# A change to a kernel

A Trainium2 kernel in raw Bass for eight cores. Each change is traced through the code before it is run; then its result is given, and at the end why.

## The inputs

From the reference program:

~~~python
D_MODEL = 2048
BATCH = 1
SEQ = 8192
DEPTH = 1
DEC_BATCH = 4
DEC_SEQ = 2048
HEAD_DIM = 128
N_HEADS_A = 8
N_KV_A = 2
N_HEADS_B = 8
D_A = N_HEADS_A * HEAD_DIM
D_KV_A = N_KV_A * HEAD_DIM
D_B = N_HEADS_B * HEAD_DIM
D_MIX = D_A + D_B
D_IN = D_A + 2 * D_KV_A + D_A + 4 * D_B
N_META = 16
GRID_W = 64
WIN_R_MAX = 8
WIN_C = 16
Q_BLOCK = 128
ROPE_THETA = 10000.0
EPS = 1e-6
def setup_inputs(seed: int = 0) -> dict:
    key = jax.random.key(seed)
    ks = jax.random.split(key, 12)
    f32 = jnp.float32
    return {
        "x_prompt": jax.random.normal(ks[0], (BATCH, SEQ, D_MODEL), f32),
        "x_sample": jax.random.normal(ks[1], (DEC_BATCH, DEC_SEQ, D_MODEL), f32),
        "meta_tokens": jax.random.normal(ks[2], (N_META, D_MODEL), f32),
        "norm_w": 1.0 + 0.02 * jax.random.normal(ks[3], (DEPTH, D_MODEL), f32),
        "w_in": jax.random.normal(ks[4], (DEPTH, D_MODEL, D_IN), f32) * D_MODEL ** -0.5,
        "q_norm_a": 1.0 + 0.02 * jax.random.normal(ks[5], (DEPTH, HEAD_DIM), f32),
        "k_norm_a": 1.0 + 0.02 * jax.random.normal(ks[6], (DEPTH, HEAD_DIM), f32),
        "q_norm_b": 1.0 + 0.02 * jax.random.normal(ks[7], (DEPTH, HEAD_DIM), f32),
        "k_norm_b": 1.0 + 0.02 * jax.random.normal(ks[8], (DEPTH, HEAD_DIM), f32),
        "rpb": 0.1 * jax.random.normal(ks[9], (DEPTH, N_HEADS_B, 2 * WIN_R_MAX - 1, 2 * WIN_C - 1), f32),
        "w_out": jax.random.normal(ks[10], (DEPTH, D_MIX, D_MODEL), f32) * D_MIX ** -0.5,
    }
~~~

## The kernel

This version passes the check below. Parts that the changes do not touch are left out, as marked.

~~~python
import contextlib
import numpy as np
import concourse.bass as bass
import concourse.mybir as mybir
from concourse.bass_utils import run_bass_kernel_spmd
F32 = mybir.dt.float32
BF16 = mybir.dt.bfloat16
ACT = mybir.ActivationFunctionType
ALU = mybir.AluOpType
AX = mybir.AxisListType
D = 2048
DIN = 6656
HD = 128
NEG = -30000.0
EPS = 1e-6
NCORES = 8
META = 12
G_QA, G_ZA, G_QB, G_KB, G_VB, G_ZB, G_OUT = 0, 6, 10, 14, 18, 22, 26
C_KV = 1024
SEQS = (
    {"tag": "p", "slots": 12, "own": 2, "nk": 64, "cls": (0, 1, 2, 2, 2, 2, 3, 4), "ncls": 5,
     "kts": [list(range(b, b + 5)) for b in range(8)]},
# ... lines 23 to 26 left out
    def __init__(self):
        self.steps, self.cnt, self.n = [], {}, {}
    def num(self, name):
        self.n[name] = self.n.get(name, 0) + 1
        return self.n[name] - 1
    def get(self, name):
        return self.cnt.get(name, 0)
    def add(self, kind, it, **incs):
        s = dict(it)
        s["kind"], s["at"] = kind, dict(self.cnt)
        for name, by in incs.items():
            self.cnt[name] = self.cnt.get(name, 0) + by
        self.steps.append(s)
def pipe(items, stages):
    n = len(items)
    for t in range(n + max(d for d, _ in stages)):
        for d, fn in stages:
            if 0 <= t - d < n:
                fn(items[t - d])
        yield
def make_plan():
    P = Plan()
    groups = []
    for _ in SEQS:
        for hp in range(4):
# ... lines 52 to 54 left out
    def issue():
        if len(loaded) < len(groups):
            i = len(loaded) % 2
            P.add("wl", {"g": groups[len(loaded)], "slot": i}, **{f"dw{i}": 16})
            loaded.append((i, P.get(f"dw{i}")))
    used = [0]
    def next_w(g):
        while len(loaded) < used[0] + 2 and len(loaded) < len(groups):
            issue()
        assert groups[used[0]] == g
        used[0] += 1
        return loaded[used[0] - 1]
    issue()
    xT = {}
    def load(it):
        if it.get("src"):
            it["x"] = P.num("x")
            P.add("load", {**it, "bias_free": free["pr"][0]}, **{f"dxf{it['x'] % 2}": 16})
    def sq(it):
        if it.get("src"):
            P.add("sq", it, xst=3)
    def sc(it):
        if it.get("src"):
            P.add("sc", it, xb=1)
    def tr(it):
        if it.get("src"):
            it["pair"] = P.num("pair") % 2
            P.add("tr", it, xtr=1)
            it["xtr"] = P.get("xtr")
    def trev(it):
        if it.get("src"):
            P.add("trev", {**it, "pfree": it.get("pfree", P.get("proj"))}, **{f"pr{it['pair']}": 1})
            xT[it["slot"]] = (f"pr{it['pair']}", P.get(f"pr{it['pair']}"))
    def pj(it):
        if it.get("first"):
            it["grp"]["w"] = next_w(it["grp"]["g"])
        it["pu"] = P.num("u") % 2
        P.add("pj", {**it, "w": it["grp"]["w"], "xT": xT.get(it.get("slot"))}, proj=1)
        it["proj"] = P.get("proj")
    def ev(it):
        pu = it["pu"]
        if it["what"] == "qk":
            it["k"] = P.num("k")
        if it["what"] == "z":
            P.add("zev", it, **{f"ev{pu}": 1})
        else:
            P.add("ev", it, **{f"ev{pu}": 1})
        it["ev"] = (f"ev{pu}", P.get(f"ev{pu}"))
    def rope(it):
        if it.get("rope"):
            it["r"] = P.num("rope") % 4
            P.add("rope", it, **{f"drope{it['r']}": 16})
            it["rope_at"] = P.get(f"drope{it['r']}")
    def kst(it):
        if it["what"] == "qk":
            P.add("kst", it, qst=4, qp=(4 if it["g"] == 1 else 2) if it.get("rope") else 0)
            it["qst"], it["qp"] = P.get("qst"), P.get("qp")
    def qtok(it):
        if it["what"] == "qk":
            P.add("qtok", it, qr=2 if it["g"] == 0 else 0, qt=1)
    def qtr(it):
        if it["what"] == "qk":
            P.add("qtr", it, ttr=1)
            it["ttr"] = P.get("ttr")
    def qcp(it):
        if it["what"] == "qk":
            P.add("qcp", it, tcp=1)
    def kv(it):
        it["pu"] = P.num("u") % 2
        it["k"] = P.num("k")
        P.add("kv", {**it, "xT": xT[it["slot"]]}, proj=1)
        it["proj"] = P.get("proj")
    def vev(it):
        P.add("vev", it, vev=1)
        it["vev"] = P.get("vev")
    def kev(it):
        P.add("kev", it, **{f"ev{it['pu']}": 1})
        it["ev"] = (f"ev{it['pu']}", P.get(f"ev{it['pu']}"))
    marks = {"out": 0, "aproj": 0}
    free = {"sc": [0, 0], "pv": [0, 0], "xtr": [0, 0], "pr": [(0, 0), (0, 0)]}
    def bproj(seq, hp):
        P.add("ones_b", {"hp": hp, "pv_at": P.get("pv")})
        own, n = seq["own"], seq["slots"]
        items = []
        for name, g, slots in (("KBT", G_KB, list(range(n)) + [META]), ("VBE", G_VB, list(range(n)) + [META]),
                               ("QTB", G_QB, range(own, own + 8)), ("ZGB", G_ZB, range(own, own + 8))):
            grp = {"g": g + hp}
            for i, slot in enumerate(slots):
                items.append({"dst": name, "slot": slot, "grp": grp, "first": i == 0, "hp": hp, "j": i if name[0] in "QZ" else slot,
                              "what": {"K": "qk", "Q": "qk", "V": "v", "Z": "z"}[name[0]], "g": {"K": 3, "Q": 2}.get(name[0], 0) if name[0] in "KQ" else None,
                              "sc_free": free["sc"][hp % 2], "pv_free": free["pv"][hp % 2], "xtr_free": free["xtr"][hp % 2]})
        yield from pipe(items, [(3, qtr), (0, pj), (1, ev), (1, kst), (2, qtok), (3, qcp)])
    def bias(seq, hp):
        P.add("bias", {"hp": hp, "tag": seq["tag"], "ncls": seq["ncls"], "pr": free["pr"][hp % 2], "out": marks["out"]}, **{f"dbias{hp % 2}": 16})
    def battn(seq, hp, gen):
        items = [{"b": b, "hl": hl, "hp": hp, "cls": seq["cls"][b], "kts": [META] + seq["kts"][b], "q": b} for b in range(8) for hl in range(2)]
        ready = {"dbias": P.get(f"dbias{hp % 2}"), "tcp": P.get("tcp"), "z": (P.get("ev0"), P.get("ev1"))}
        pv0 = P.get("pv")
        for n, it in enumerate(items):
            it.update(ready)
            it["pv_free"] = pv0 + max(0, n - 2)
        def bs(it):
            it["pair"] = P.num("pair") % 2
            it["i"] = P.num("b")
            P.add("bs", it, sc=1)
            it["sc"] = P.get("sc")
        def badd(it):
            P.add("badd", it, **{f"pr{it['pair']}": 1})
            it["add"] = (f"pr{it['pair']}", P.get(f"pr{it['pair']}"))
        def bexp(it):
            P.add("bexp", it, bex=1)
            it["bex"] = P.get("bex")
        def bpv(it):
            P.add("bpv", it, pv=1)
            it["pv"] = P.get("pv")
        def bfin(it):
            P.add("bfin", it, rl=1, og=1)
        for _ in pipe(items, [(0, bs), (0, badd), (0, bexp), (1, bpv), (1, bfin)]):
            for _ in range(3):
                next(gen, None)
        free["sc"][hp % 2], free["pv"][hp % 2] = P.get("sc"), P.get("pv")
        free["pr"][hp % 2] = (P.get("pr0"), P.get("pr1"))
        o = {"src": "ZGB", "hp": hp, "pair": P.num("pair") % 2, "pfree": marks["out"]}
        P.add("tr", {**o, "og": P.get("og")}, xtr=1)
        o["xtr"] = P.get("xtr")
        P.add("trev", o, **{f"pr{o['pair']}": 1})
        free["xtr"][hp % 2] = P.get("xtr")
    def kvphase(seq):
        nk = seq["nk"]
        P.add("ones_a", {"pv_at": P.get("pv")})
        items = []
        for t in range(nk + 1):
            it = {"t": t, "np": 128 if t < nk else 16, "what": "qk", "g": 1, "dst": "KAT", "tag": seq["tag"], "rope": (seq["tag"], t)}
            if t == nk:
                it["slot"] = META
# ... lines 190 to 195 left out
            items.append(it)
        yield from pipe(items, [(0, load), (3, tr), (5, vev), (3, trev), (5, kev), (2, rope), (5, kst), (2, sc), (1, sq), (6, qtok),
                                (7, qtr), (7, qcp), (4, kv)])
    def aproj(seq):
        items = []
        for what, g in (("qk", G_QA), ("z", G_ZA)):
            for hp in range(4):
                grp = {"g": g + hp}
                for j in range(8):
                    items.append({"dst": "QTA" if what == "qk" else "ZGA", "slot": seq["own"] + j, "j": j, "grp": grp, "first": j == 0, "hp": hp,
                                  "what": what, "g": 0, "rope": (seq["tag"] + "q", j) if what == "qk" else None})
        yield from pipe(items, [(4, qtr), (0, rope), (0, pj), (1, ev), (3, qtok), (1, kst), (4, qcp)])
    def aattn(seq):
        nk = seq["nk"]
# ... lines 210 to 214 left out
        def score(it):
            it["i"] = P.num("a")
            it["pair"] = P.num("apair") % 3
            P.add("as", it, asc=1)
            it["asc"] = P.get("asc")
            P.add("aexp", it, **{f"pr{it['pair']}": 1})
            it["exp"] = (f"pr{it['pair']}", P.get(f"pr{it['pair']}"))
        def apv(it):
            P.add("apv", it, pv=1)
            if it["end"]:
                P.add("aoev", {**it, "pv": P.get("pv"), "e": P.num("oe") % 2}, oev=1, rl=1, og=1)
# ... lines 226 to 232 left out
    def outproj(seq):
# ... lines 234 to 239 left out
        def xres(it):
            it["y"] = P.num("y") % 4
            P.add("xres", it, **{f"dxr{it['y']}": 16})
            it["xres"] = P.get(f"dxr{it['y']}")
        def yst(it):
            P.add("yst", it, **{f"dout{it['y']}": 16})
        yield from pipe(items, [(4, ev), (4, yst), (0, xres), (3, pj)])
    def norms(seq):
        slots = list(range(seq["slots"])) + ([META] if seq["tag"] == "p" else [])
        items = [{"src": (seq["tag"], s), "slot": s, "pfree": marks["aproj"]} for s in slots]
        yield from pipe(items, [(0, load), (3, tr), (3, trev), (2, sc), (1, sq)])
    for seq in SEQS:
        if seq["tag"] == "p":
# ... lines 253 to 264 left out
        for hp in range(4):
# ... lines 266 to 290 left out
def build_program():
    P = make_plan()
    nc = bass.Bass("TRN2", target_bir_lowering=False)
    es = contextlib.ExitStack()
    def dram(name, shape, kind="ExternalInput", dt=F32):
        return nc.dram_tensor(name, list(shape), dt, kind=kind).ap()
# ... lines 297 to 309 left out
    with es:
        base = (nc.sbuf_base + 63) // 64 * 64
        cursor = [base]
        def place(name, shape, dt, offset=None):
            size = int(np.prod(shape[1:])) * (4 if dt == F32 else 2)
            if offset is None:
                offset = cursor[0]
                cursor[0] += (size + 31) // 32 * 32
            return nc.alloc_sbuf_tensor_at(name, list(shape), dt, offset=offset)
        def area(size):
            cursor[0] += (size + 31) // 32 * 32
            return cursor[0] - (size + 31) // 32 * 32
        identb = place("identb", [128, 128], BF16)
        normw = place("normw", [128, 16], F32)
        gt = place("gt", [128, 4, 128], F32)
        gmx = place("gmx", [128, 8], F32)
        negc = place("negc", [128, 2], F32)
        epst = place("epst", [128, 1], F32)
        st = [place(f"st{i}", [128, 4], F32) for i in range(2)]
        wst = [place(f"wst{i}", [128, 8], F32) for i in range(4)]
        rl = place("rl", [128, 4], F32)
        junk = place("junk", [128, 256], BF16)
        qt = [place(f"qt{i}", [128, 256], BF16) for i in range(2)]
        ws = [place(f"ws{i}", [128, 16, 256], BF16) for i in range(2)]
        xnT = place("xnT", [128, 13, 16, 128], BF16)
        OTB = place("OTB", [128, 8, 1024], BF16)
        o_og = area(16384)
        OGA = place("OGA", [128, 8, 1024], BF16, o_og)
        wkv = place("wkv", [128, 16, 512], BF16, o_og)
        o_x = area(24576)
        xf = [place(f"xf{i}", [128, D], F32, o_x + 8192 * i) for i in range(2)]
        xb = [place(f"xb{i}", [128, D], BF16, o_x + 16384 + 4096 * i) for i in range(2)]
        QTA = place("QTA", [128, 8, 1024], BF16, o_x)
        PT = [place(f"PT{i}", [128, 1024], BF16, o_x + 16384 + 2048 * i) for i in range(3)]
        PTB = [place(f"PTB{i}", [128, 768], BF16, o_x + 16384 + 1536 * i) for i in range(3)]
        o_r = area(66656)
        KAT = place("KAT", [128, 2, 8208], BF16, o_r)
        VAE = place("VAE", [128, 65, 2, 130], BF16, o_r + 32832)
        KBT = [place(f"KBT{i}", [128, 2, 13 * 128], BF16, o_r + 21760 * i) for i in range(2)]
        VBE = [place(f"VBE{i}", [128, 13, 2, 130], BF16, o_r + 21760 * i + 6656) for i in range(2)]
        QTB = [place(f"QTB{i}", [128, 2, 1024], BF16, o_r + 21760 * i + 13440) for i in range(2)]
        ZGB = [place(f"ZGB{i}", [128, 8, 256], BF16, o_r + 21760 * i + 17536) for i in range(2)]
        BIAS = [place("BIAS0", [128, 5, 2, 768], BF16, o_x), place("BIAS1", [128, 5, 2, 768], BF16, o_r + 43520)]
        OTA = place("OTA", [128, 8, 1024], BF16, o_r + 43520)
        rpbt = place("rpbt", [128, 3720], F32, o_r)
        gsqt = place("gsqt", [128, 512], F32, o_r + 14880)
        o_g = area(13312)
        rope_t = [place(f"rope{i}", [128, 2, 128], F32, o_g + 1024 * i) for i in range(4)]
        wxg = [place(f"wxg{i}", [128, 256], F32, o_g + 4096 + 1024 * i) for i in range(2)]
        wt2 = [place(f"wt2{i}", [128, 256], F32, o_g + 6144 + 1024 * i) for i in range(2)]
        wt1 = [place(f"wt1{i}", [128, 256], F32, o_g + 8192 + 1024 * i) for i in range(2)]
        wk = [place(f"wk{i}", [128, 256], F32, o_g + 10240 + 1024 * i) for i in range(3)]
        SB = [place(f"SB{i}", [128, 768], F32, o_g + 3072 * i) for i in range(2)]
        OE = [place(f"OE{i}", [128, 2, 2, 129], F32, o_g + 2112 * i) for i in range(2)]
        xres = [place(f"xres{i}", [128, 256], F32, o_g + 4224 + 1024 * i) for i in range(4)]
        ysb = [place(f"ysb{i}", [128, 256], F32, o_g + 1024 * i) for i in range(4)]
        assert cursor[0] <= nc.sbuf_usable_end, (cursor[0], nc.sbuf_usable_end)
        psA = es.enter_context(nc.psum_tensor("psA", [128, 6, 512], F32))
        psB = es.enter_context(nc.psum_tensor("psB", [128, 2, 512], F32))
        names = ["dc", "dcp", "ini", "iniA", "dwk", "xst", "xb", "xtr", "pr0", "pr1", "pr2", "proj", "ev0", "ev1", "vev", "qst", "qp", "qr",
                 "qt", "ttr", "tcp", "sc", "bex", "pv", "rl", "og", "asc", "oev"]
        names += [f"{n}{i}" for n in ("dxf", "dw", "dbias") for i in range(2)] + [f"{n}{i}" for n in ("drope", "dxr", "dout") for i in range(4)]
        sem = {n: es.enter_context(nc.semaphore(n)) for n in names}
        class Engine:
            def __init__(self, e):
                self.e, self.passed = e, {}
            def wait_ge(self, name, value):
                if value > self.passed.get(name, 0):
                    self.passed[name] = value
                    self.e.wait_ge(sem[name], value)
        def proj_bank(pu):
            return psA[:, 5, :] if pu == 0 else psB[:, 0, :]
        def pair_bf(p):
            return psA[:, 2 * p:2 * p + 2, :].bitcast(BF16).rearrange("p a n -> p (a n)")
        def pair_f(p):
            return psA[:, 2 * p:2 * p + 2, :].rearrange("p a n -> p (a n)")
        psT = psB[:, 1, :].bitcast(BF16)
        psOB = psA[:, 4, 0:129]
        def pso(j):
            return psB[:, j // 2, (j % 2) * 256:(j % 2) * 256 + 129]
        def heads(t):
            return t.rearrange("p (h d) -> p h d", h=2)
        def rows(s):
            name, t = s["src"]
            src = {"xall": xall, "rest": xrest, "p": xloc["p"], "s": xloc["s"]}[name]
            return src[t * 128:(t + 1) * 128, :]
        def qk_dst(s):
            if s["dst"] == "KAT":
                return KAT[:, :, s["t"] * 128:s["t"] * 128 + s["np"]]
            j = s["j"]
            if s["dst"] == "QTA":
                return QTA[:, 2 * s["hp"]:2 * s["hp"] + 2, j * 128:(j + 1) * 128]
            return (KBT if s["dst"] == "KBT" else QTB)[s["hp"] % 2][:, :, j * 128:(j + 1) * 128]
        def w_src(g):
            if g < G_OUT:
                return w_in[:, g * 256:(g + 1) * 256].rearrange("(c p) n -> p c n", p=128)
            return w_out[:, (g - G_OUT) * 256:(g - G_OUT + 1) * 256].rearrange("(c p) n -> p c n", p=128)
        def sync_program():
# ... lines 408 to 412 left out
            for s in P.steps:
                at = lambda n: s["at"].get(n, 0)
                kind = s["kind"]
                if kind == "load":
                    i = s["x"] % 2
                    sp.wait_ge("xb", s["x"] - 1)
                    sp.wait_ge("asc", at("asc"))
                    sp.wait_ge("pr0", s["bias_free"][0])
                    sp.wait_ge("pr1", s["bias_free"][1])
                    SP.dma_start(out=xf[i][:], in_=rows(s)).then_inc(sem[f"dxf{i}"], 16)
                elif kind == "rope":
                    r = s["r"]
                    sp.wait_ge("qp", at("qp"))
                    sp.wait_ge("qr", at("qr"))
                    sp.wait_ge("bex", at("bex"))
                    src = ropes[s["rope"][0]][s["rope"][1], :, :, :]
                    SP.dma_start(out=rope_t[r][:], in_=src).then_inc(sem[f"drope{r}"], 16)
                elif kind == "xres":
                    y, j, n = s["y"], s["j"], s["n"]
                    sp.wait_ge("qt", at("qt"))
                    sp.wait_ge("og", at("og"))
                    sp.wait_ge("ev0", at("ev0"))
                    sp.wait_ge("ev1", at("ev1"))
                    src = xloc[s["tag"]][(s["own"] + j) * 128:(s["own"] + j + 1) * 128, n * 256:(n + 1) * 256]
                    SP.dma_start(out=xres[y][:], in_=src).then_inc(sem[f"dxr{y}"], 16)
            for y in range(4):
                sp.wait_ge(f"dout{y}", P.get(f"dout{y}"))
        def pool_program():
            po, POOL = Engine(nc.gpsimd), nc.gpsimd
            POOL.dma_start(out=identb[:], in_=identd[:, :]).then_inc(sem["dcp"], 16)
            for s in P.steps:
# ... lines 444 to 448 left out
                elif kind == "wkv":
                    po.wait_ge("xtr", at("xtr"))
                    POOL.dma_start(out=wkv[:], in_=w_in[:, C_KV:C_KV + 512].rearrange("(c p) n -> p c n", p=128)).then_inc(sem["dwk"], 16)
                elif kind == "bias":
# ... lines 453 to 456 left out
                    po.wait_ge("proj", s["out"])
                    dst = BIAS[hp % 2][:].rearrange("p c h n -> p (c h n)")[:, 0:s["ncls"] * 1536]
                    POOL.dma_start(out=dst, in_=biases[s["tag"]][hp, :, :, :].rearrange("p c n -> p (c n)")).then_inc(sem[f"dbias{hp % 2}"], 16)
                elif kind == "kst" and s.get("rope"):
                    k, b, q0 = s["k"] % 3, s["k"] % 2, at("qp")
                    rt = rope_t[s["r"]]
                    po.wait_ge(*s["ev"])
                    po.wait_ge("qt", s["k"] - 1)
                    po.wait_ge("bex", at("bex"))
                    POOL.tensor_tensor(out=heads(wxg[b][:]), in0=heads(wk[k][:]), in1=gt[:, s["g"], :].unsqueeze(1).broadcast_to([128, 2, 128]),
                                       op=ALU.mult).then_inc(sem["qp"], 1)
                    po.wait_ge("qp", q0 + 1)
                    po.wait_ge(f"drope{s['r']}", s["rope_at"])
# ... lines 470 to 472 left out
                    for hh in range(2):
                        for h2 in range(2):
                            ins = POOL.tensor_tensor(out=ov[:, 2 * hh:2 * hh + 2, h2, :], in0=xv[:, 2 * hh:2 * hh + 2, 1 - h2, :],
                                                     in1=sv[:, :, h2, :], op=ALU.mult)
                    ins.then_inc(sem["qp"], 1)
                    if s["g"] == 1:
                        POOL.tensor_tensor(out=heads(wt1[b][:]), in0=heads(wxg[b][:]), in1=rt[:, 0, :].unsqueeze(1).broadcast_to([128, 2, 128]),
                                           op=ALU.mult).then_inc(sem["qp"], 1)
                        po.wait_ge("qp", q0 + 3)
                        POOL.tensor_tensor(out=wt1[b][:], in0=wt1[b][:], in1=wt2[b][:], op=ALU.add).then_inc(sem["qp"], 1)
        def act_program():
            ac, ACTE = Engine(nc.scalar), nc.scalar
            ac.wait_ge("ini", 5)
            ACTE.activation(out=negc[:], in_=negc[:], func=ACT.Ln, scale=128.0).then_inc(sem["iniA"], 1)
            ac.wait_ge("iniA", 1)
            ACTE.activation(out=negc[:], in_=negc[:], func=ACT.Exp, scale=0.5).then_inc(sem["iniA"], 1)
            ac.wait_ge("ini", N_INI)
            for s in P.steps:
                at = lambda n: s["at"].get(n, 0)
                kind = s["kind"]
                if kind == "sq":
                    x, i = s["x"], s["x"] % 2
                    ac.wait_ge(f"dxf{i}", 16 * (x // 2 + 1))
                    ac.wait_ge("xtr", at("xtr"))
                    ac.wait_ge("pv", at("pv"))
                    ACTE.activation(out=xb[i][:], in_=xf[i][:], func=ACT.Square, accum_out=st[i][:, 0:1]).then_inc(sem["xst"], 1)
                    ac.wait_ge("xst", 3 * x + 1)
                    ACTE.activation(out=st[i][:, 1:2], in_=st[i][:, 0:1], func=ACT.Ln, scale=1.0 / D, bias=epst[:]).then_inc(sem["xst"], 1)
                    ac.wait_ge("xst", 3 * x + 2)
                    ACTE.activation(out=st[i][:, 2:3], in_=st[i][:, 1:2], func=ACT.Exp, scale=-0.5).then_inc(sem["xst"], 1)
                elif kind == "kev":
                    k = s["k"]
                    ac.wait_ge("vev", s["vev"])
                    ac.wait_ge("qt", k - 2)
                    ACTE.copy(out=wk[k % 3][:], in_=proj_bank(s["pu"])[:, 0:256]).then_inc(sem[f"ev{s['pu']}"], 1)
                elif kind == "kst":
                    k, q0 = s["k"] % 3, at("qst")
                    w = wst[s["k"] % 4]
                    ac.wait_ge(*s["ev"])
                    ac.wait_ge("qt", s["k"] - 3)
                    for h in range(2):
                        hs = slice(h * 128, (h + 1) * 128)
                        ACTE.activation(out=junk[:, hs], in_=wk[k][:, hs], func=ACT.Square, accum_out=w[:, h:h + 1]).then_inc(sem["qst"], 1)
                    ac.wait_ge("qst", q0 + 2)
                    ACTE.activation(out=w[:, 2:4], in_=w[:, 0:2], func=ACT.Ln, scale=1.0 / HD, bias=epst[:]).then_inc(sem["qst"], 1)
                    ac.wait_ge("qst", q0 + 3)
                    ACTE.activation(out=w[:, 4:6], in_=w[:, 2:4], func=ACT.Exp, scale=-0.5).then_inc(sem["qst"], 1)
                elif kind == "zev":
                    ac.wait_ge("proj", s["proj"])
                    if s["dst"] == "ZGB":
                        ac.wait_ge("xtr", s["xtr_free"])
                        dst = ZGB[s["hp"] % 2][:, s["j"], :]
                    else:
                        ac.wait_ge("xtr", at("xtr"))
                        dst = OGA[:, s["j"], s["hp"] * 256:(s["hp"] + 1) * 256]
                    ACTE.activation(out=dst, in_=proj_bank(s["pu"])[:, 0:256], func=ACT.Silu).then_inc(sem[f"ev{s['pu']}"], 1)
                elif kind == "bexp":
                    n = 128 * len(s["kts"])
                    ac.wait_ge(*s["add"])
                    ac.wait_ge("pv", s["pv_free"])
                    ac.wait_ge("xtr", at("xtr"))
                    ACTE.activation(out=PTB[s["i"] % 3][:, 0:n], in_=SB[s["i"] % 2][:, 0:n], func=ACT.Exp, bias=negc[:, 1:2]).then_inc(sem["bex"], 1)
                elif kind == "aexp":
                    p = s["i"] % 3
                    ac.wait_ge("asc", s["asc"])
                    ac.wait_ge("pv", at("pv"))
                    ac.wait_ge("xtr", at("xtr"))
                    pr = s["pair"]
                    if len(s["cs"]) == 2:
                        ACTE.activation(out=PT[p][:].rearrange("p (a n) -> p a n", a=2), in_=psA[:, 2 * pr:2 * pr + 2, :], func=ACT.Exp,
                                        bias=negc[:, 0:1]).then_inc(sem[f"pr{pr}"], 1)
                    else:
                        ACTE.activation(out=PT[p][:16, 0:512], in_=psA[:16, 2 * pr, :], func=ACT.Exp,
                                        bias=negc[:16, 0:1]).then_inc(sem[f"pr{pr}"], 1)
                elif kind == "yst":
                    y, j, n = s["y"], s["j"], s["n"]
                    ac.wait_ge(*s["ev"])
                    dst = yout[0 if s["tag"] == "p" else 1, j * 128:(j + 1) * 128, n * 256:(n + 1) * 256]
                    ACTE.dma_start(out=dst, in_=ysb[y][:]).then_inc(sem[f"dout{y}"], 16)
        def dve_program():
            dv, DVE = Engine(nc.vector), nc.vector
            ini = sem["ini"]
            dv.wait_ge("dc", 96)
            gsq = gsqt[:].rearrange("p (g d) -> p g d", g=4)
            DVE.memset(epst[:], EPS).then_inc(ini, 1)
            DVE.tensor_tensor(out=gsq, in0=gt[:], in1=gt[:], op=ALU.mult).then_inc(ini, 1)
            dv.wait_ge("ini", 2)
            DVE.tensor_reduce(out=gmx[:, 0:4], in_=gsq, axis=AX.X, op=ALU.max).then_inc(ini, 1)
            dv.wait_ge("ini", 3)
            DVE.tensor_tensor(out=negc[:, 0:1], in0=gmx[:, 0:1], in1=gmx[:, 1:2], op=ALU.mult).then_inc(ini, 1)
            DVE.tensor_tensor(out=negc[:, 1:2], in0=gmx[:, 2:3], in1=gmx[:, 3:4], op=ALU.mult).then_inc(ini, 1)
            sc = float(HD) ** -0.5
            DVE.tensor_scalar(out=gt[:, 0, :], in0=gt[:, 0, :], scalar1=sc, scalar2=None, op0=ALU.mult).then_inc(ini, 1)
            DVE.tensor_scalar(out=gt[:, 2, :], in0=gt[:, 2, :], scalar1=sc, scalar2=None, op0=ALU.mult).then_inc(ini, 1)
            DVE.tensor_reduce(out=gmx[:, 4:5], in_=rpbt[:], axis=AX.X, op=ALU.max).then_inc(ini, 1)
            dv.wait_ge("ini", 8)
            DVE.tensor_scalar(out=gmx[:, 5:6], in0=gmx[:, 4:5], scalar1=0.0, scalar2=None, op0=ALU.max).then_inc(ini, 1)
            dv.wait_ge("iniA", 2)
            dv.wait_ge("ini", 9)
            DVE.tensor_tensor(out=negc[:, 1:2], in0=negc[:, 1:2], in1=gmx[:, 5:6], op=ALU.add).then_inc(ini, 1)
            dv.wait_ge("ini", 10)
            DVE.tensor_scalar(out=negc[:], in0=negc[:], scalar1=-1.0, scalar2=None, op0=ALU.mult).then_inc(ini, 1)
            dv.wait_ge("ini", N_INI)
            for s in P.steps:
                at = lambda n: s["at"].get(n, 0)
                kind = s["kind"]
                if kind == "sc":
                    i = s["x"] % 2
                    dv.wait_ge("xst", 3 * s["x"] + 3)
                    DVE.tensor_scalar(out=xb[i][:], in0=xf[i][:], scalar1=st[i][:, 2:3], scalar2=None, op0=ALU.mult).then_inc(sem["xb"], 1)
                elif kind == "trev":
                    dv.wait_ge("xtr", s["xtr"])
                    pr = sem[f"pr{s['pair']}"]
                    if s["src"] == "ZGB":
                        dv.wait_ge("proj", s["pfree"])
                        DVE.tensor_copy(out=OTB[:, 2 * s["hp"]:2 * s["hp"] + 2, :].rearrange("p h t -> p (h t)"), in_=pair_bf(s["pair"])).then_inc(pr, 1)
                    elif s["src"] == "OGA":
                        dv.wait_ge("pv", s["pv_at"])
                        DVE.tensor_copy(out=OTA[:, 2 * s["h2"]:2 * s["h2"] + 2, :].rearrange("p h t -> p (h t)"), in_=pair_bf(s["pair"])).then_inc(pr, 1)
                    else:
                        dv.wait_ge("proj", s["pfree"])
                        DVE.tensor_tensor(out=xnT[:, s["slot"], :, :], in0=pair_bf(s["pair"]).rearrange("p (c t) -> p c t", c=16),
                                          in1=normw[:, :].unsqueeze(2).broadcast_to([128, 16, 128]), op=ALU.mult).then_inc(pr, 1)
                elif kind == "ones_b":
                    if s["hp"] < 2:
                        dv.wait_ge("pv", s["pv_at"])
                        DVE.memset(VBE[s["hp"]][:, :, :, 128:129], 1.0)
                elif kind == "ones_a":
                    dv.wait_ge("pv", s["pv_at"])
                    dv.wait_ge("xtr", at("xtr"))
                    DVE.memset(VAE[:, :, :, 128:129], 1.0)
                elif kind == "ev":
                    src = proj_bank(s["pu"])[:, 0:256]
                    done = sem[f"ev{s['pu']}"]
                    dv.wait_ge("proj", s["proj"])
                    if s["what"] == "qk":
                        dv.wait_ge("qt", s["k"] - 2)
                        DVE.tensor_copy(out=wk[s["k"] % 3][:], in_=src).then_inc(done, 1)
                    elif s["what"] == "v":
                        dv.wait_ge("pv", s["pv_free"])
                        DVE.tensor_copy(out=VBE[s["hp"] % 2][:, s["slot"], :, 0:128], in_=heads(src)).then_inc(done, 1)
                    else:
                        y = s["y"]
                        dv.wait_ge(f"dxr{y}", s["xres"])
                        dv.wait_ge(f"dout{y}", at(f"dout{y}"))
                        DVE.tensor_tensor(out=ysb[y][:], in0=src, in1=xres[y][:], op=ALU.add).then_inc(done, 1)
                elif kind == "vev":
                    m = s["np"]
                    dv.wait_ge("proj", s["proj"])
                    DVE.tensor_copy(out=VAE[:m, s["t"], :, 0:128], in_=heads(proj_bank(s["pu"])[:m, 256:512])).then_inc(sem["vev"], 1)
                elif kind == "qtok":
                    k = s["k"]
                    w, q, b = wst[k % 4], qt[k % 2], k % 2
                    rs = w[:, 4:6].unsqueeze(2).broadcast_to([128, 2, 128])
                    dv.wait_ge("qst", s["qst"])
                    dv.wait_ge("ttr", k - 1)
                    if not s.get("rope"):
                        for h in range(2):
                            hs = slice(h * 128, (h + 1) * 128)
                            ins = DVE.scalar_tensor_tensor(out=q[:, hs], in0=wk[k % 3][:, hs], scalar=w[:, 4 + h:5 + h], in1=gt[:, s["g"], :],
                                                           op0=ALU.mult, op1=ALU.mult)
                        ins.then_inc(sem["qt"], 1)
                        continue
                    dv.wait_ge("qp", s["qp"])
                    if s["g"] == 0:
                        r0 = at("qr")
                        dv.wait_ge(f"drope{s['r']}", s["rope_at"])
                        Cb = rope_t[s["r"]][:, 0, :].unsqueeze(1).broadcast_to([128, 2, 128])
                        DVE.tensor_tensor(out=heads(wt1[b][:]), in0=heads(wxg[b][:]), in1=Cb, op=ALU.mult).then_inc(sem["qr"], 1)
                        dv.wait_ge("qr", r0 + 1)
                        DVE.tensor_tensor(out=wt1[b][:], in0=wt1[b][:], in1=wt2[b][:], op=ALU.add).then_inc(sem["qr"], 1)
                        dv.wait_ge("qr", r0 + 2)
                    DVE.tensor_tensor(out=heads(q[:]), in0=heads(wt1[b][:]), in1=rs, op=ALU.mult).then_inc(sem["qt"], 1)
                elif kind == "qcp":
                    dv.wait_ge("ttr", s["ttr"])
                    if s["dst"] in ("KBT", "QTB"):
                        dv.wait_ge("sc", s["sc_free"])
                        dv.wait_ge("pv", s["pv_free"])
                    elif s["dst"] == "KAT":
                        dv.wait_ge("sc", at("sc"))
                    else:
                        dv.wait_ge("xtr", at("xtr"))
                    m = s.get("np", 128)
                    DVE.tensor_copy(out=qk_dst(s), in_=heads(psT[:, 0:256])[:, :, 0:m]).then_inc(sem["tcp"], 1)
                elif kind == "badd":
                    n, i = 128 * len(s["kts"]), s["i"]
                    dv.wait_ge("sc", s["sc"])
                    dv.wait_ge(f"dbias{s['hp'] % 2}", s["dbias"])
                    dv.wait_ge("bex", i - 1)
                    for y in range(4):
                        dv.wait_ge(f"dout{y}", at(f"dout{y}"))
                    DVE.tensor_tensor(out=SB[i % 2][:, 0:n], in0=pair_f(s["pair"])[:, 0:n], in1=BIAS[s["hp"] % 2][:, s["cls"], s["hl"], 0:n],
                                      op=ALU.add).then_inc(sem[f"pr{s['pair']}"], 1)
                elif kind == "bfin":
                    z = ZGB[s["hp"] % 2][:, s["b"], s["hl"] * 128:(s["hl"] + 1) * 128]
                    dv.wait_ge("pv", s["pv"])
                    dv.wait_ge("ev0", s["z"][0])
                    dv.wait_ge("ev1", s["z"][1])
                    dv.wait_ge("og", at("og"))
                    DVE.reciprocal(out=rl[:, 0:1], in_=psOB[:, 128:129]).then_inc(sem["rl"], 1)
                    dv.wait_ge("rl", at("rl") + 1)
                    DVE.scalar_tensor_tensor(out=z, in0=psOB[:, 0:128], scalar=rl[:, 0:1], in1=z, op0=ALU.mult, op1=ALU.mult).then_inc(sem["og"], 1)
                elif kind == "aoev":
                    o = OE[s["e"]]
                    dv.wait_ge("pv", s["pv"])
                    dv.wait_ge("qp", at("qp"))
                    dv.wait_ge("ev0", at("ev0"))
                    dv.wait_ge("ev1", at("ev1"))
                    DVE.tensor_copy(out=o[:], in_=psB[:].rearrange("p a (b c) -> p a b c", b=2)[:, :, :, 0:129]).then_inc(sem["oev"], 1)
                    dv.wait_ge("oev", at("oev") + 1)
                    dv.wait_ge("og", at("og"))
                    DVE.reciprocal(out=rl[:].rearrange("p (a b c) -> p a b c", a=2, b=2), in_=o[:, :, :, 128:129]).then_inc(sem["rl"], 1)
                    dv.wait_ge("rl", at("rl") + 1)
                    for j in range(4):
                        z = OGA[:, s["qc"] * 4 + j, s["h"] * 128:(s["h"] + 1) * 128]
                        ins = DVE.scalar_tensor_tensor(out=z, in0=o[:, j // 2, j % 2, 0:128], scalar=rl[:, j:j + 1], in1=z, op0=ALU.mult, op1=ALU.mult)
                    ins.then_inc(sem["og"], 1)
        def pe_program():
            pe, PE = Engine(nc.tensor), nc.tensor
            pe.wait_ge("dcp", 16)
            pe.wait_ge("ini", N_INI)
            for s in P.steps:
                at = lambda n: s["at"].get(n, 0)
                kind = s["kind"]
                if kind == "tr":
                    p = s["pair"]
                    pe.wait_ge(f"pr{p}", at(f"pr{p}"))
                    if s["src"] in ("ZGB", "OGA"):
                        pe.wait_ge("og", s["og"])
                    else:
                        pe.wait_ge("xb", s["x"] + 1)
                    for c in range(16):
                        if s["src"] == "ZGB":
                            blk = ZGB[s["hp"] % 2][:, c % 8, (c // 8) * 128:(c // 8) * 128 + 128]
                        elif s["src"] == "OGA":
                            h = 2 * s["h2"] + c // 8
                            blk = OGA[:, c % 8, h * 128:(h + 1) * 128]
                        else:
                            blk = xb[s["x"] % 2][:, c * 128:(c + 1) * 128]
                        ins = PE.transpose(out=pair_bf(p)[:, c * 128:(c + 1) * 128], in_=blk, identity=identb[:])
                    ins.then_inc(sem["xtr"], 1)
                elif kind in ("pj", "kv"):
                    pu = s["pu"]
                    pe.wait_ge(f"ev{pu}", at(f"ev{pu}"))
                    pe.wait_ge("pr2" if pu == 0 else "oev", at("pr2") if pu == 0 else at("oev"))
                    if kind == "kv":
                        pe.wait_ge("dwk", at("dwk"))
# ... lines 720 to 737 left out
                elif kind == "qtr":
                    pe.wait_ge("qt", s["k"] + 1)
                    pe.wait_ge("tcp", at("tcp"))
                    pe.wait_ge("oev", at("oev"))
                    for h in range(2):
                        ins = PE.transpose(out=psT[:, h * 128:(h + 1) * 128], in_=qt[s["k"] % 2][:, h * 128:(h + 1) * 128], identity=identb[:])
                    ins.then_inc(sem["ttr"], 1)
                elif kind == "bs":
                    p, hl, b, i = s["pair"], s["hl"], s["b"], s["hp"] % 2
                    pe.wait_ge(f"pr{p}", at(f"pr{p}"))
                    pe.wait_ge("tcp", s["tcp"])
                    for n, kt in enumerate(s["kts"]):
                        ins = PE.matmul(pair_f(p)[:, n * 128:(n + 1) * 128], lhsT=KBT[i][:, hl, kt * 128:(kt + 1) * 128],
                                        rhs=QTB[i][:, hl, b * 128:(b + 1) * 128], start=True, stop=True)
                    ins.then_inc(sem["sc"], 1)
                elif kind == "bpv":
                    hl, i, pt = s["hl"], s["hp"] % 2, PTB[s["i"] % 3]
                    pe.wait_ge("bex", s["bex"])
                    pe.wait_ge("og", at("og"))
                    pe.wait_ge("pr2", at("pr2"))
                    pe.wait_ge("ev0", s["z"][0])
                    pe.wait_ge("ev1", s["z"][1])
                    last = len(s["kts"]) - 1
                    for n, kt in enumerate(s["kts"]):
                        ins = PE.matmul(psOB, lhsT=pt[:, n * 128:(n + 1) * 128], rhs=VBE[i][:, kt, hl, 0:129], start=(n == 0), stop=(n == last))
                    ins.then_inc(sem["pv"], 1)
                elif kind == "as":
                    p, g = s["pair"], s["h"] // 4
                    pe.wait_ge(f"pr{p}", at(f"pr{p}"))
                    if s["i"] % (16 * (s["nk"] // 2 + 1)) < 3 or s["u"] == 0:
                        pe.wait_ge("tcp", at("tcp"))
                        pe.wait_ge("og", at("og") if p == 2 else 0)
                        pe.wait_ge("ev0", at("ev0"))
                    for i, c in enumerate(s["cs"]):
                        m = 128 if c < s["nk"] else 16
                        ins = PE.matmul(psA[:m, 2 * p + i, :], lhsT=KAT[:, g, c * 128:c * 128 + m], rhs=QTA[:, s["h"], s["qc"] * 512:(s["qc"] + 1) * 512],
                                        start=True, stop=True)
                    ins.then_inc(sem["asc"], 1)
                elif kind == "apv":
                    g, pt = s["h"] // 4, PT[s["i"] % 3]
                    pe.wait_ge(*s["exp"])
                    if s["u"] == 0:
                        pe.wait_ge("oev", at("oev"))
                        pe.wait_ge("ev1", at("ev1"))
                        pe.wait_ge("tcp", at("tcp"))
                    for i, c in enumerate(s["cs"]):
                        m = 128 if c < s["nk"] else 16
                        for j in range(4):
                            ins = PE.matmul(pso(j), lhsT=pt[:m, i * 512 + j * 128:i * 512 + (j + 1) * 128], rhs=VAE[:m, c, g, 0:129],
                                            start=(s["u"] == 0 and i == 0 and j % 2 == 0), stop=s["end"], skip_group_check=True)
                    ins.then_inc(sem["pv"], 1)
        sync_program()
        pool_program()
# ... lines 791 to 794 left out
N_INI = 11
def _rope_tables(rows, cols):
    half = 64
    inv = (10000.0 ** (-np.arange(0, half, 2, dtype=np.float32) / half)).astype(np.float32)
    ar = rows.astype(np.float32)[:, None] * inv[None, :]
    ac = cols.astype(np.float32)[:, None] * inv[None, :]
    cr, sr, cc, sc = np.cos(ar), np.sin(ar), np.cos(ac), np.sin(ac)
    C = np.concatenate([cr, cr, cc, cc], axis=1)
    S = np.concatenate([-sr, sr, -sc, sc], axis=1)
    return np.stack([C, S], axis=1).astype(np.float32)
def _tile_rope(T):
    p = np.arange(128)
    return _rope_tables(2 * T + p // 64, p % 64)
def _meta_rope():
    r = np.zeros((128,), np.int64) - 1
    c = np.arange(128) % 16
    return _rope_tables(r, c)
def _tables(tag, rows, tiles, copied, rpb):
# ... lines 813 to 816 left out
    for b in range(8):
        if seq["cls"].index(seq["cls"][b]) != b:
            continue
        T = tiles[seq["own"] + b]
# ... lines 821 to 832 left out
_NC_CACHE = {}
def kernel(x_prompt, x_sample, meta_tokens, norm_w, w_in, q_norm_a, k_norm_a, q_norm_b, k_norm_b, rpb, w_out):
# ... lines 835 to 845 left out
    def tile(xs, t):
        return xs[t * 128:(t + 1) * 128]
# ... lines 848 to 877 left out
    for i in range(NCORES):
# ... lines 879 to 881 left out
        for j in range(8):
            T = 15 - j if hi else j
# ... lines 884 to 886 left out
~~~

## The check

Each version is built for the chip and then run in the instruction-level simulator with its race detector on. The run must end, and the outputs must be finite and agree with the reference within bounds. A version can fail by a data race, a semaphore race, a deadlock, NaN or inf, wrong values, a read of memory that it has not written, or a refusal by the build. The simulator fills memory that was never written with NaN and refuses most reads of bytes that still belong to an earlier tile. The race detector takes semaphore waits and drains, with what follows from them, as order. Queue order serves between TensorE's matmuls and transposes, except in the row-tile case below; on another engine it does not order a compute instruction's write after an earlier compute instruction's read, whatever the distance. It also counts as data races, when nothing orders them, two engines on one PSUM bank and 32-partition quadrant, reads included; two matmuls from different row tiles of one tiling mode into one bank and quadrant; and two Pool instructions in which different Q7 cores both read or both write the same 16 partitions, the cores being counted from each operand's start partition. A wait on an engine's compute instruction covers its earlier compute instructions. Most reads of SBUF or PSUM bytes last written under another tensor's name are refused, padding included.

## Change 1, to the kernel above

~~~diff
--- before.py
+++ after.py
@@ -96,7 +96,7 @@
         if it["what"] == "qk":
             it["k"] = P.num("k")
         if it["what"] == "z":
-            P.add("zev", it, **{f"ev{pu}": 1})
+            P.add("zev", it, ze=1, zs=2, **{f"ev{pu}": 1})
         else:
             P.add("ev", it, **{f"ev{pu}": 1})
         it["ev"] = (f"ev{pu}", P.get(f"ev{pu}"))
@@ -351,6 +351,7 @@
         ZGB = [place(f"ZGB{i}", [128, 8, 256], BF16, o_r + 21760 * i + 17536) for i in range(2)]
         BIAS = [place("BIAS0", [128, 5, 2, 768], BF16, o_x), place("BIAS1", [128, 5, 2, 768], BF16, o_r + 43520)]
         OTA = place("OTA", [128, 8, 1024], BF16, o_r + 43520)
+        ze = [place(f"ze{i}", [128, 256], F32, o_x + 20992 + 1024 * i) for i in range(2)]
         rpbt = place("rpbt", [128, 3720], F32, o_r)
         gsqt = place("gsqt", [128, 512], F32, o_r + 14880)
         o_g = area(13312)
@@ -367,7 +368,7 @@
         psA = es.enter_context(nc.psum_tensor("psA", [128, 6, 512], F32))
         psB = es.enter_context(nc.psum_tensor("psB", [128, 2, 512], F32))
         names = ["dc", "dcp", "ini", "iniA", "dwk", "xst", "xb", "xtr", "pr0", "pr1", "pr2", "proj", "ev0", "ev1", "vev", "qst", "qp", "qr",
-                 "qt", "ttr", "tcp", "sc", "bex", "pv", "rl", "og", "asc", "oev"]
+                 "qt", "ttr", "tcp", "sc", "bex", "pv", "rl", "og", "asc", "oev", "ze", "zs"]
         names += [f"{n}{i}" for n in ("dxf", "dw", "dbias") for i in range(2)] + [f"{n}{i}" for n in ("drope", "dxr", "dout") for i in range(4)]
         sem = {n: es.enter_context(nc.semaphore(n)) for n in names}
         class Engine:
@@ -519,13 +520,8 @@
                     ACTE.activation(out=w[:, 4:6], in_=w[:, 2:4], func=ACT.Exp, scale=-0.5).then_inc(sem["qst"], 1)
                 elif kind == "zev":
                     ac.wait_ge("proj", s["proj"])
-                    if s["dst"] == "ZGB":
-                        ac.wait_ge("xtr", s["xtr_free"])
-                        dst = ZGB[s["hp"] % 2][:, s["j"], :]
-                    else:
-                        ac.wait_ge("xtr", at("xtr"))
-                        dst = OGA[:, s["j"], s["hp"] * 256:(s["hp"] + 1) * 256]
-                    ACTE.activation(out=dst, in_=proj_bank(s["pu"])[:, 0:256], func=ACT.Silu).then_inc(sem[f"ev{s['pu']}"], 1)
+                    ac.wait_ge("xtr", at("xtr"))
+                    ACTE.activation(out=ze[s["pu"]][:], in_=proj_bank(s["pu"])[:, 0:256], func=ACT.Exp, scale=-1.0).then_inc(sem["ze"], 1)
                 elif kind == "bexp":
                     n = 128 * len(s["kts"])
                     ac.wait_ge(*s["add"])
@@ -535,6 +531,8 @@
                 elif kind == "aexp":
                     p = s["i"] % 3
                     ac.wait_ge("asc", s["asc"])
+                    ac.wait_ge("ev0", at("ev0"))
+                    ac.wait_ge("ev1", at("ev1"))
                     ac.wait_ge("pv", at("pv"))
                     ac.wait_ge("xtr", at("xtr"))
                     pr = s["pair"]
@@ -616,6 +614,19 @@
                         dv.wait_ge(f"dxr{y}", s["xres"])
                         dv.wait_ge(f"dout{y}", at(f"dout{y}"))
                         DVE.tensor_tensor(out=ysb[y][:], in0=src, in1=xres[y][:], op=ALU.add).then_inc(done, 1)
+                elif kind == "zev":
+                    e = ze[s["pu"]]
+                    if s["dst"] == "ZGB":
+                        dst = ZGB[s["hp"] % 2][:, s["j"], :]
+                    else:
+                        dst = OGA[:, s["j"], s["hp"] * 256:(s["hp"] + 1) * 256]
+                    dv.wait_ge("ze", at("ze") + 1)
+                    DVE.tensor_scalar(out=e[:], in0=e[:], scalar1=1e30, scalar2=1.0, op0=ALU.min, op1=ALU.add).then_inc(sem["zs"], 1)
+                    dv.wait_ge("zs", at("zs") + 1)
+                    DVE.reciprocal(out=e[:], in_=e[:]).then_inc(sem["zs"], 1)
+                    dv.wait_ge("zs", at("zs") + 2)
+                    dv.wait_ge("xtr", s["xtr_free"] if s["dst"] == "ZGB" else at("xtr"))
+                    DVE.tensor_tensor(out=dst, in0=proj_bank(s["pu"])[:, 0:256], in1=e[:], op=ALU.mult).then_inc(sem[f"ev{s['pu']}"], 1)
                 elif kind == "vev":
                     m = s["np"]
                     dv.wait_ge("proj", s["proj"])
~~~

### Trace

1. Hunks in order.
- `ev()` in the plan: a `zev` step now also counts `ze=1, zs=2`, beside `ev{pu}`.
- New buffers `ze0`, `ze1`: [128, 256] F32, at `o_x + 20992` and `o_x + 22016`, 1024 bytes each, inside an existing area.
- Two new semaphores, `ze` and `zs`.
- Scalar `zev`: waits `proj` and all `xtr` so far, writes exp(-z) to `ze[pu]`, increments `ze`. The write to `ZGB`/`OGA` and the `ev` increment leave this engine.
- `aexp`: waits `ev0` and `ev1` as of its plan position.
- Vector `zev`: clamp and add in place, reciprocal in place, then PSUM times `ze` into `ZGB` or `OGA`, incrementing `ev{pu}`.

2. What shares the bytes of `ze`? In offsets from `o_x`: `xf` covers 0..16384, `xb0` 16384..20480, `xb1` 20480..24576, `QTA` 0..16384, `BIAS0` 0..15360. `PT2` covers 20480..22528. `PTB2` starts at 16384+3072 = 19456 and ends at 20992. `ze0` is 20992..22016 and `ze1` 22016..23040. So the neighbours are `xb1` and `PT2` only; `PTB2` ends exactly where `ze0` begins. The area ends at 24576, so there is no overrun and no space growth.

3. Counts. `at` is taken before the increments, so the first `zev` has `at("ze")` = 0 and `at("zs")` = 0. The Vector engine waits `ze` 1, the clamp raises `zs` to 1, the wait for 1 passes, the reciprocal raises it to 2, and the wait for 2 passes. The second step has 1 and 2 and waits 2, 3, 4. Per seq there are 32 B steps and 32 A steps, so after 64 steps the values are 64 and 128, matching the plan. Each in-place read-after-write has its semaphore wait, which the Trainium skill's Vector page demands, since the drain alone does not make it safe.

4. Can the Scalar engine overwrite `ze[pu]` while the Vector multiply two items earlier still reads it? In `bproj` a tick runs `pj(t)` and then `ev(t-1)`, so `pj(t)` has `ev(t-2)` in its snapshot, which is the same `pu`. TensorE waits `ev{pu}` at that count, then increments `proj`, and the Scalar `zev` waits `s["proj"]`. The `ev` increment now sits on the multiply, the last reader of `ze[pu]`. The chain is multiply → `ev` → matmul → `proj` → Exp. The first Z item follows a Q item with the same alternation, and the last two Z items behave alike.

5. PSUM bank. Exp reads `proj_bank(pu)` (psA bank 5 or psB bank 0), and the Vector engine then reads the same bank. It waits `ze`, incremented by the Exp's completion, so the two readers never overlap. The clamp touches SBUF only. The next matmul into that bank waits the `ev` of the multiply. In attention, `as` waits `ev0` and `apv` waits `ev1` before taking banks 5 and 6; both counts now come after both reads. Parts of `pe_program` for `pj`/`kv` are left out, but their wait `ev{pu}` at `at(...)` is printed.

6. `xb1` before `ze`. Its bytes are written by `sq` and `sc` and read by `tr`. The Exp waits `xtr` at its plan position, and each such `tr` waited `xb`; earlier writers and readers are ordered. Could a later `tr` read an `xb1` that `ze` has clobbered? That needs norms or kvphase to straddle a `zev` in the plan. The main loop is partly left out. In `bproj` the Z items come after the K, V and Q items, and K alone needs every slot's `xT`, so norms are through by then. In `aproj` the Z half follows 32 Q items, whose `QTA` overlays `xf`, so kvphase loads cannot be outstanding there.

7. `xb1` after `ze`: the next writer is `sq` on the Scalar engine, while the Vector engine reads `ze`. `sq` waits `xtr` at its position. After a B group that includes the `ZGB` transpose, which waits `og`, and `og` comes from `bfin` after the Vector `zev` steps. `battn` offers 17 × 3 = 51 generator ticks and `bproj` with 12 slots needs 42 + 3 = 45, so all of the next group's `zev` steps stand before that `tr` too. After an A phase, the `OGA` transpose gives the same chain.

8. `PT2`. `aexp` writes `PT2` over `ze0` and half of `ze1`. The two added waits, `ev0` and `ev1` at `at(...)`, put those writes after every Vector multiply of `aproj`. In the other direction, a later seq's Exp over `PT2` follows the `apv` reads: its `proj` wait covers earlier TensorE work. `apv` reads `PT2` only where `aexp` has just written it, 16 rows by 512 columns for the meta chunk included, so no `ze` bytes reach a matmul.

9. Destinations. `OGA` shares bytes with `wkv`: the Exp waits `proj`, which covers the `kv` reads, and the Vector write follows the Exp. The previous `OGA` readers are covered by `xtr`. `ZGB` keeps its `xtr_free` wait, now on the Vector engine. `ZGB` also overlays `KAT`/`VAE`; TensorE reads of those precede `proj`, and the write follows through `ze`. Readers in place: `bfin` waits `s["z"]` and `aoev` waits `ev0`/`ev1`, which now order a Vector write before a Vector read by semaphore. `ready["z"]` is captured after that group's `bproj`.

10. Do the moved increments leave `ev{pu}` ambiguous, being raised by both engines? Each increment needs its own matmul's `proj`, and that matmul waited the preceding count; increments on one semaphore are strictly serial.

11. Deadlock: the Scalar half waits on its own earlier `pj` and earlier `tr`; the Vector half waits on the Scalar half of the same step; `aexp` waits only counts before it. Every engine walks `P.steps` in order, and these waits point backward or to the other half of the same step, so they close no cycle.

12. Legality and values. The Vector multiply takes one PSUM input and one SBUF input, all at partition 0, as the Trainium skill's PSUM page allows. z / (1 + exp(-z)) is silu. The arguments are of order one, so Exp stays finite, and the clamp bounds it further. `ze` is written in full, under its own name, before each read. The multiply writes bf16 to SBUF, never to PSUM.

13. Weighing: no fault was met. The riskiest access is the Exp into bytes shared with `PT2` and `xb1`; it is closed by `ac.wait_ge("xtr", at("xtr"))` before it and by the `ev0`/`ev1` waits in `aexp` after it. The remaining doubt is the unprinted main-loop order. The forecast is that the version passes.

Verdict before the run: it passes the check (chance of passing: 89 in 100).

### Result

The version passed the check. It also gave the right result on a Trainium2 chip.

## Why change 1 passed

A near version failed with a data race:

~~~text
RaceCondition: Single-core race (core 0)
WRITE(PT2_72) without proper synchronization with prior op WRITE(ze1_90) which is DVE instruction #2444, but this WRITE is only synchronized with DVE instructions through #2442.
Prior Instruction I-14313 : DVE Reciprocal out=[dt.float32@ze1_90_set:[[256, 128], [1, 256]]] in=[dt.float32@ze1_90_set:[[256, 128], [1, 256]]]  update:S[zs]++1
Current Instruction I-8236 : ACT Activation out=[dt.bfloat16@PT2_72_set:[[1024, 128], [1, 1024]]] in=[dt.float32@psA_set+2048:[[3072, 128], [1, 1024]], dt.float32@negc_47_set:[[2, 128], [1, 1]], 1, 0] func=ActivationFunctionType.Exp  update:S[pr2]++1
~~~

From that version to this one:

~~~diff
--- before.py
+++ after.py
@@ -532,4 +532,6 @@
                     p = s["i"] % 3
                     ac.wait_ge("asc", s["asc"])
+                    ac.wait_ge("ev0", at("ev0"))
+                    ac.wait_ge("ev1", at("ev1"))
                     ac.wait_ge("pv", at("pv"))
                     ac.wait_ge("xtr", at("xtr"))
~~~

The easiest place to break is the overlay: `ze0` and `ze1` lie at `o_x + 20992` to `o_x + 23040`, and `PT[2]` covers 20480 to 22528, so `PT2` takes all of `ze0` and half of `ze1`. In `aproj` the Vector engine now rewrites `ze` in place, reads it in the final multiply and only then raises `ev{pu}`. The Scalar engine then writes `PT2` in `aexp`.

The lines that keep this right are the added `ac.wait_ge("ev0", at("ev0"))` and `ac.wait_ge("ev1", at("ev1"))` in `aexp`. The last multiply on each parity raises its `ev`, so both waits cover every clamp, reciprocal and multiply before the write.

The near version lacks exactly these two lines. Its message names the Scalar Exp into `PT2_72` (I-8236) against the Vector Reciprocal on `ze1_90` (I-14313), Vector instruction #2444, with order only through #2442. In it `apair` 2 scores into banks 4 and 5, for which `as` waits `ev0` but not `ev1`; the `ev1` wait stands in `apv`, at `u == 0`. That this is why parity 1 was the uncovered one is likely. The checker's rule, from the message, is that a write needs synchronisation with the earlier engine's access.

The trace in hindsight. The forecast was right. Step 8 decided it: `PT2` overlies `ze0` and half of `ze1`, and the two `aexp` waits order it. The near run confirms that for `ze1`. Step 5 says "`as` waits `ev0` and `apv` waits `ev1`" as if always; the waits stand under conditions, `s["u"] == 0` for `apv`. Steps 6 and 7 rested partly on the left-out main loop and guessed at which generator `battn` drains; the pass settles that doubt for the simulator, and the reported chip result shows right values for that run.

To carry over. When a change puts a new scratch buffer over bytes another phase uses and moves its last reader to another engine, check that the next writer of those bytes waits for an increment that covers that reader, for every parity: the reader's own, that of a later compute instruction on its engine, or one that follows a wait or an explicit drain covering it, directly or through a chain.
